# A change to a kernel

A Trainium2 kernel in Tile. Each change is traced through the code before it is run; then its result is given, and at the end why.

## The inputs

From the reference program:

~~~python
D_MODEL = 1024
BATCH = 1
SEQ = 512
DEPTH = 1
CTX_LEN = 256
GRID_W = 64
N_HEADS = 16
N_KV_HEADS = 4
GROUP = N_HEADS // N_KV_HEADS
HEAD_DIM = D_MODEL // N_HEADS
ATTN_WIDTH = N_HEADS * HEAD_DIM
KV_WIDTH = N_KV_HEADS * HEAD_DIM
WINDOW = 128
Q_BLOCK = 128
ROPE_BASE = 10000.0
CONV_WIDTH = D_MODEL
CONV_SIZE = 3
N_EXPERTS = 16
EXPERT_FF = D_MODEL
CAPACITY_FACTOR = 2
N_MOD = 6
IN_WIDTH = ATTN_WIDTH + 2 * KV_WIDTH + 3 * CONV_WIDTH + 2 * D_MODEL
EPS = 1e-6
NEG_INF = -1e30
CHUNK = 64
EXPAND = 2
E_A = EXPAND * D_MODEL // 2
E_B = EXPAND * D_MODEL // 2
A_GROUPS = 8
A_BLOCK = 128
B_GROUPS = 8
CONV_WIDTH_2 = 31
PLE_DIM = 256
NORM_EPS = 1e-6
LN_EPS = 1e-5
N_IN = 3 * E_A + 3 * E_B + 2 * D_MODEL
SPLIT_IDX = [E_A, 2 * E_A, 3 * E_A, 3 * E_A + E_B, 3 * E_A + 2 * E_B,
             3 * E_A + 3 * E_B, 3 * E_A + 3 * E_B + D_MODEL]
_drawn_inputs = setup_inputs
def setup_inputs(seed=0):
    out = dict(first_inputs(seed))
    for name, value in second_inputs(seed + 1).items():
        if name != "x":
            out[name + "_2"] = value
    return out
def setup_inputs(seed=0):
    import zlib
    import numpy as np
    out = dict(_drawn_inputs(seed))
    spreads = {}
    factors = {'ctx': 4.488,
     'b_mod': 2.902,
     'norm1_g': 6.328,
     'attn_sink': 8.0,
     'norm2_g': 28.949,
     'final_norm_g': 2.942,
     'b_in_2': 5.691,
     'a_ln_g_2': 22.746,
     'a_ln_b_2': 56.334,
     'a_bs_2': 8.874,
     'b_conv_b_2': 8.0,
     'b_gn_g_2': 16.178,
     'b_gn_b_2': 43.548,
     'ple_norm_g_2': 38.319,
     'c_ctx': 2.89}
    for name, (base, spread) in spreads.items():
        noise = np.random.default_rng([zlib.crc32(name.encode()), seed]).standard_normal(out[name].shape)
        drawn = base * np.exp(spread * noise) if base else spread * noise
        out[name] = jnp.asarray(drawn.astype(out[name].dtype))
    for name, factor in factors.items():
        out[name] = (out[name] * factor).astype(out[name].dtype)
    return out
~~~

## The kernel

This version passes the check below. Parts that the changes do not touch are left out, as marked.

~~~python
from contextlib import ExitStack
import numpy as np
import concourse.bass as bass
import concourse.tile as tile
from concourse import mybir
from concourse._compat import with_exitstack
F32 = mybir.dt.float32
F32R = mybir.dt.float32r
BF16 = mybir.dt.bfloat16
AF = mybir.ActivationFunctionType
OP = mybir.AluOpType
PSUM = bass.MemoryType.PSUM
T, D, L, HD, NE, CAP = 512, 1024, 256, 64, 16, 64
KT = D // 128
NT = T // 128
NEG = -1e30
def _layout(*parts):
    out, off = {}, 0
    for name, n in parts:
# ... lines 20 to 49 left out
def tile_two_blocks(ctx: ExitStack, tc: tile.TileContext, a, out, dbg=None):
# ... lines 51 to 54 left out
    cp = ctx.enter_context(tc.tile_pool(name="cp", bufs=1))
    bp = ctx.enter_context(tc.tile_pool(name="bp", bufs=10))
    wp = ctx.enter_context(tc.tile_pool(name="wp", bufs=2))
    def big(name, shape, dt=F32):
        return bp.tile([128] + shape, dt, name=name, tag="B")
    def flat(name):
        v = a[name]
        if len(v.shape) > 1:
            names = " ".join(f"d{i}" for i in range(len(v.shape)))
            v = v.rearrange(f"{names} -> ({names})")
        return v
    def rows(name):
        v = flat(name)
        return v.rearrange("(r p) -> r p", p=128), v.shape[0] // 128
# ... lines 69 to 75 left out
    ep = pe_.enter_context(tc.tile_pool(name="ep", bufs=6))
    pa = ExitStack()
    psA = pa.enter_context(tc.tile_pool(name="psA", bufs=6, space=PSUM))
    cur = {"ps": psA}
    def bank(name="pb", shape=(512,), dt=F32):
        return cur["ps"].tile([128] + list(shape), dt, name=name, tag="b")
    def bank2(name="s2"):
        return cur["ps"].tile([128, 1024], F32, name=name, tag="s2", bufs=1)
# ... lines 84 to 90 left out
    vc = ep.tile([16, 128], F32, name="vc", tag="vc", bufs=1)
# ... lines 92 to 94 left out
    xb = [big(f"x{i}", [2, D]) for i in range(2)]
    cb = big("ctx", [2, D])
# ... lines 97 to 102 left out
    col, used = {}, []
    vt_ = big("vrows", [4, 128])
    vt = [vt_[:, i] for i in range(4)]
    loads = []
    for gi, g in enumerate(groups):
        r = 0
        for n in g:
            v, k = rows(n)
            loads.append((vt[gi][r:r + k], v))
            col[n] = (gi, r)
            r += k
        used.append(r)
    cw_rows, _ = rows("b_conv_w_2")
    c1 = 128 - used[1]
    loads += [(vt[1][used[1]:128], cw_rows[0:c1]), (vt[2], cw_rows[c1:c1 + 128]),
# ... lines 118 to 121 left out
    def mod_load(n):
        ws = []
        for half in range(2):
            w = ep.tile([128, 4, 512], F32, name="wm", tag="wm")
            SP.dma_start(out=w, in_=w_mod[half * 512:half * 512 + 512, n * 512:n * 512 + 512]
                         .rearrange("(k p) n -> p k n", p=128))
            ws.append(w)
# ... lines 129 to 131 left out
    cols = [cp.tile([128, 128], F32, name=f"cols{gi}") for gi in range(4)]
    def column(name, i, n=1):
        gi, r = col[name]
        return cols[gi][:, r + i:r + i + n]
    def ctap(tap, ct):
        r = tap * 8 + ct
        gi, r = (1, used[1] + r) if r < c1 else ((2, r - c1) if r < c1 + 128 else (3, r - c1 - 128))
        return cols[gi][:, r:r + 1]
    def brows(tag, name, off=0, n=D, q=None):
        t_ = gp.tile([128, n], F32, name=tag + name, tag=tag)
        (q or POOL).dma_start(out=t_, in_=brow(name, off, n))
        return t_
    mhalf = cp.tile([128, 1], F32, name="mhalf")
    DVE.memset(mhalf, -0.5)
    def power(dst):
        POOL.tensor_tensor(dst, dst, mhalf.to_broadcast(list(dst.shape)), op=OP.pow)
# ... lines 148 to 150 left out
    class Weights:
        def __init__(self, specs, allocs=None):
            self.allocs = {} if allocs is None else allocs
            self.specs, self.raw, self.parts = specs, {}, {}
            self.nd = self.ns = 0
        def load(self, upto):
            while self.nd <= min(upto, len(self.specs) - 1):
                w, c0 = self.specs[self.nd][:2]
                k = w.shape[0] // 128
                raw = wp.tile([128, k, 256], F32, name="wr", tag="wr")
# ... lines 161 to 163 left out
        def begin(self):
            while True:
# ... lines 166 to 169 left out
                raw = self.raw.pop(i)
                if kind != "raw":
                    break
                self.parts[i] = raw
            sh = list(raw.shape[1:])
# ... lines 175 to 179 left out
            self.parts[i] = (hi, lo)
            self.load(i + 2)
            return raw, hi, lo
        def steps(self, i, n=4):
            if i < self.ns or i >= len(self.specs):
                return []
            st = []
            def step(j):
                if not st:
                    st.extend(self.begin())
                raw, hi, lo = st
                k = raw.shape[1] // n
                ks = slice(k * j, k * j + k)
                ACT.activation(hi[:, ks], raw[:, ks], AF.Copy)
                DVE.tensor_sub(lo[:, ks], raw[:, ks], hi[:, ks].bitcast(F32))
            return [lambda j=j: step(j) for j in range(n)]
        def split(self, upto):
            while self.ns <= min(upto, len(self.specs) - 1):
                for f in self.steps(self.ns):
                    f()
        def get(self, i):
            if i not in self.parts and self.specs[i][2:] == ("raw",):
# ... lines 202 to 204 left out
                return self.raw.pop(i)
            self.split(i)
            return self.parts.pop(i)
    class Split:
        def __init__(self, name, n, alloc=None, k=KT):
            alloc = alloc or big
# ... lines 211 to 223 left out
        PE.matmul(ps, ah, bl, start=False, stop=False)
        PE.matmul(ps, al, bh, start=False, stop=last)
    def gemm_ct(ps, w, m, xs, nk=KT):
        wh, wl = w
        ms = slice(m * 128, m * 128 + 128)
        for k in range(nk):
            mm3(ps, wh[:, k, ms], wl[:, k, ms], xs.hi(k), xs.lo(k), k == 0, k == nk - 1)
            yield
    def gemm_tc(ps, w, t, xs, nk=KT):
        wh, wl = w
        ts = slice(t * 128, t * 128 + 128)
        for k in range(nk):
            mm3(ps, xs.hi(k, ts), xs.lo(k, ts), wh[:, k], wl[:, k], k == 0, k == nk - 1)
            if k % 2:
                yield
    def run(gen):
        for _ in gen:
            pass
    RATE = 1.75
    class Filler:
        def __init__(self):
            self.q, self.late, self.acc = [], [], 0.0
        def add(self, gen):
            self.q.append(gen)
        def defer(self, steps, fn):
            self.late.append([steps, fn])
        def tick(self):
            for e in self.late:
                e[0] -= 1
            due = [e for e in self.late if e[0] <= 0]
            self.late = [e for e in self.late if e[0] > 0]
            for e in due:
                e[1]()
        def fill(self, n):
            while n > 0 and self.q:
                try:
                    next(self.q[0])
                    n -= 1
                    self.tick()
                except StopIteration:
                    self.q.pop(0)
        def share(self, rate):
            self.acc += rate
            n = int(self.acc)
            self.acc -= n
            self.fill(n)
        def flush(self):
            while self.late:
                self.late.pop(0)[1]()
        def drain(self):
            self.fill(1e9)
        def run(self, gen):
            for _ in gen:
                self.tick()
    F = Filler()
    p_ = bank()
    PE.transpose(p_[:, :16], vc, ident[:16, :16])
    sT = cp.tile([128, KT, 32], F32, name="sT")
    DVE.memset(sT, 0.0)
    ACT.activation(sT[:, :, 0:2], p_[:, :16].rearrange("p (i k) -> p k i", i=2), AF.Silu)
    modc = cp.tile([128, 48, 2], F32, name="modc")
    def put_cols(gi, n=128):
        p_ = bank()
        PE.transpose(p_[:, :n], vt[gi][:n], ident[:n, :n])
        ACT.activation(cols[gi][:, :n], p_[:, :n], AF.Copy)
    def mod_rows4(n, ws):
        p_ = bank()
        for half in range(2):
            for j in range(4):
                PE.matmul(p_[32 * j:32 * j + 32], sT[:, half * 4 + j, :], ws[half][:, j, :], start=(half == 0),
                          stop=(half == 1), tile_position=(0, 32 * j))
        mr = ep.tile([128, 512], F32, name="mr", tag="mr", bufs=2)
        ACT.activation(mr, p_, AF.Copy)
        return mr
    def mod_cols(n, mr):
        p_ = bank()
        for j in range(4):
            PE.matmul(p_[:, 2 * j:2 * j + 2], mr[:, j * 128:j * 128 + 128], C("sel"), start=True, stop=True)
        DVE.tensor_add(modc[:, 4 * n:4 * n + 4, :], p_[:, 0:8].rearrange("p (a b) -> p a b", b=2),
                       column("b_mod", 4 * n, 4)[:, :, None].to_broadcast([128, 4, 2]))
# ... lines 304 to 310 stand in the diff
        for t in (t0, t0 + 1):
            ACT.activation(bank2("junk"), src6(t), AF.Square, accum_out=ss[:, t:t + 1])
        rstd(rs[:, t0:t0 + 2], ss[:, t0:t0 + 2], D, 1e-6)
        for t in (t0, t0 + 1):
            DVE.tensor_scalar(src6(t), src6(t), rs[:, t:t + 1], None, op0=OP.mult)
    w_in, w_pa1, w_pc1, w_o1 = a["w_in"][0], a["w_proj_attn"][0], a["w_proj_conv"][0], a["w_out"][0]
    specs = [(w_in, 1024), (w_in, 1280), (w_in, 0)]
    mods = [(w_mod, 2048 + 256 * i, "raw") for i in range(16)]
    specs.append(mods.pop(0))
    for g in range(4):
        part = [(w_in, 256 * (g + 1))] if g < 3 else []
        part += [(w_in, 1536 + 256 * g), (w_in, 3584 + 256 * g), (w_in, 2560 + 256 * g)]
        for p_ in part:
            specs.append(p_)
            if mods:
                specs.append(mods.pop(0))
    for j in range(4):
        specs += [(w_in, 4608 + 256 * j), (w_pa1, 256 * j), (w_in, 5632 + 256 * j), (w_pc1, 256 * j)]
    specs += [(w_o1, 0), (w_o1, 256, "b2"), (w_o1, 512), (w_o1, 768, "b2")]
    wallocs = {}
    W = Weights(specs, wallocs)
    ci = [0]
    def nextw():
        i = ci[0]
        ci[0] += 1
        return i, W.get(i)
    W.load(1)
    mws[1] = mod_load(1)
    mws[3] = mod_load(3)
    for d_, v in loads[2:]:
        SP.dma_start(out=d_, in_=v)
    cst2 = cp.tile([128, CL["cmask"].start - nc0], F32, name="cst2", tag="cst2")
    SP.dma_start(out=cst2, in_=a["consts"][:, nc0:CL["cmask"].start])
    sink = cp.tile([128, 16], F32, name="sink")
    SP.dma_start(out=sink, in_=brow("attn_sink", 0, 16))
    wr_ = cp.tile([128, KT, 16], F32, name="wr_")
    SP.dma_start(out=wr_, in_=a["w_router"][0].rearrange("(k p) e -> p k e", p=128))
    identr = cp.tile([128, 128], F32R, name="identr")
    DVE.tensor_copy(identr, ident)
    put_cols(0, 56)
    def xT(k):
        p_ = bank()
        for i in range(4):
            PE.transpose(p_[:, i * 128:i * 128 + 128], src6(i)[:, k * 128:k * 128 + 128], ident)
        if k % 2:
            ACT.activation(xt[k // 4][:, k % 4], p_, AF.Copy)
        else:
            DVE.tensor_copy(xt[k // 4][:, k % 4], p_)
    def cT(k):
        p_ = bank("pb", (2, 256))
        for j in range(2):
            for i in range(2):
                PE.transpose(p_[:, j, i * 128:i * 128 + 128],
                             src6(4 + i)[:, (k + j) * 128:(k + j) * 128 + 128], ident)
        ACT.activation(ct_[:, k:k + 2], p_, AF.Copy)
    for k in range(4):
        xT(k)
    mr = mod_rows4(0, mws[0])
# ... lines 369 to 376 stand in the diff
    mod_cols(2, mr)
    ga1 = cp.tile([128, 8, 2], F32, name="ga1")
    hc = Split("hc", 256)
    hx = Split("hx", 512)
    def gain1(k0):
# ... lines 382 to 391 stand in the diff
    zer = ep.tile([1, 512], BF16, name="zer", tag="zer", bufs=1)
    DVE.memset(zer, 0.0)
    kvc = bank2("kvc")
    kacc, vacc = [bank("ka") for _ in range(2)], [bank("va") for _ in range(2)]
    for p_ in (*kacc, kvc[:, 0:512], *vacc, kvc[:, 512:1024]):
        PE.matmul(p_, zer[:, 0:128], zer, start=True, stop=False)
    kacc.append(kvc[:, 0:512])
    vacc.append(kvc[:, 512:1024])
    def kv_mm(acc, w, k):
        for part, t0, src in ((2, 0, hc), (0, 0, hx), (1, 2, hx)):
            for j in range(2):
                ts = slice((t0 + j) * 128, (t0 + j) * 128 + 128)
                ps = acc[part][:, 256 * j:256 * j + 256]
                for xh, wz in ((src.hi, 0), (src.hi, 1), (src.lo, 0)):
                    PE.matmul(ps, xh(k, ts), w[wz][:, k], start=False, stop=(k == KT - 1 and j == 1 and xh == src.lo))
    def both(k):
        modulated(hc, ct_[:, k], k, 1)
# ... lines 409 to 436 stand in the diff
    def rope(ps, t0):
        r = sp.tile([128, 2, 4, 64], F32, name="rope", tag="rope", bufs=1)
        s = sp.tile([128, 2, 4, 64], F32, name="ropes", tag="ropes", bufs=1)
        pv = ps.rearrange("p t (h d) -> p t h d", d=64)
        cs = C("cos").rearrange("p (t d) -> p t d", d=64)[:, t0:t0 + 2, None, :].to_broadcast([128, 2, 4, 64])
        DVE.tensor_mul(r, pv, cs)
        sn = C("sin").rearrange("p (t h z f) -> p t h z f", h=2, z=2, f=16)
        p5 = ps.rearrange("p t (q h z f) -> p t q h z f", h=2, z=2, f=16)
        s5 = s.rearrange("p t q (h z f) -> p t q h z f", h=2, z=2, f=16)
        for j in range(2):
            for h in range(2):
                DVE.tensor_mul(s5[:, j, :, h], p5[:, j, :, h, ::-1, :],
                               sn[:, t0 + j, None, h].to_broadcast([128, 4, 2, 16]))
        DVE.tensor_add(r, r, s)
        return r
    kT = [kv.tile([128, 2, 768], F32R, name=f"kT{g}", tag=f"kT{g}") for g in range(4)]
    V = kv.tile([128, 6, 256], F32, name="V", tag="V")
    def k_post(part):
        pk = kacc[part].rearrange("p (t c) -> p t c", t=2)
        kst = big("kst", [2, 4, 2, 2, 64], F32R)
        if part == 2:
            kr = sp.tile([128, 2, 4, 64], F32, name="rope", tag="rope", bufs=1)
            DVE.tensor_copy(kr, pk.rearrange("p t (h d) -> p t h d", d=64))
        else:
            kr = rope(pk, 2 * part)
        for j in range(2):
            ACT.activation(kst[:, j, :, 0, 0, :], kr[:, j], AF.Copy)
            DVE.tensor_copy(kst[:, j, :, 0, 1, :], kst[:, j, :, 0, 0, :].bitcast(F32))
            DVE.tensor_sub(kst[:, j, :, 1, 0, :], kr[:, j], kst[:, j, :, 0, 0, :].bitcast(F32))
            DVE.tensor_copy(kst[:, j, :, 1, 1, :], kst[:, j, :, 1, 0, :].bitcast(F32))
        return kst
    def k_T(part, kst):
        for g in range(4):
            p_ = bank("pT", (2, 2, 128), F32R)
            for j in range(2):
                for z in range(2):
                    PE.transpose(p_[:, z, j, :], kst[:, j, g, z].rearrange("p a d -> p (a d)"), identr)
            dst = kT[g][:, :, part * 256:part * 256 + 256].rearrange("p z (j q) -> p z j q", j=2)
            if g % 2:
                DVE.tensor_copy(dst, p_.bitcast(F32))
            else:
# ... lines 478 to 495 stand in the diff
    yT = [big(f"yT{i}", [4, 512]) for i in range(2)]
    qTs = {}
    qdone = [-1]
    def ahead(nxt, step):
        if nxt and step in (6, 8, 10, 12):
            nxt.pop(0)()
    def q_group(g):
        i, w = nextw()
        nxt = W.steps(i + 1)
        qT = big("qT", [4, 512], F32R)
        qTs[g] = qT
        def q_T(tp, qst):
            for hp in range(2):
                p_ = bank("pT", (2, 2, 128), F32R)
                for hh in range(2):
                    for j in range(2):
                        PE.transpose(p_[:, hh, j, :], qst[:, j, 2 * hp + hh].rearrange("p a d -> p (a d)"), identr)
                dst = qT[:, 2 * hp:2 * hp + 2, tp * 256:tp * 256 + 256].rearrange("p i (j q) -> p i j q", j=2)
                ACT.activation(dst, p_.bitcast(F32), AF.Copy)
            if tp:
                qdone[0] = g
        for tp in range(2):
            pq = bank("pq", (2, 256))
            for j in range(2):
                for s, _ in enumerate(gemm_tc(pq[:, j], w, 2 * tp + j, hx)):
                    ahead(nxt, 8 * tp + 4 * j + s)
                    yield
            qr = rope(pq, 2 * tp)
            qst = sp.tile([128, 2, 4, 2, 64], F32R, name="qst", tag="qst", bufs=1)
            ACT.activation(qst[:, :, :, 0, :], qr, AF.Copy)
            DVE.tensor_sub(qst[:, :, :, 1, :], qr, qst[:, :, :, 0, :].bitcast(F32))
            F.defer(9, lambda tp=tp, qst=qst: q_T(tp, qst))
    def ct_chunk(xs, post, hooks=None):
        i, w = nextw()
        nxt = W.steps(i + 1)
        hooks = hooks or {}
        for m in range(2):
            p_ = bank()
            for s, _ in enumerate(gemm_ct(p_, w, m, xs)):
                ahead(nxt, 8 * m + s)
                for h in hooks.get(8 * m + s, ()):
                    h()
                yield
            post(m, p_)
    def mod256(n, pool):
        i, w = nextw()
        p_ = bank("pb", (256,))
        for k in range(KT):
            j = k % 4
            PE.matmul(p_[32 * j:32 * j + 32], sT[:, k, :], w[:, k], start=(k < 4), stop=(k >= 4),
                      tile_position=(0, 32 * j))
        mr = pool.tile([128, 256], F32, name="mr", tag="mr", bufs=1)
        ACT.activation(mr, p_, AF.Copy)
        def rest():
            p_ = bank("pb", (256,))
            c = 16 + 2 * n
            for j in range(2):
                PE.matmul(p_[:, 2 * j:2 * j + 2], mr[:, j * 128:j * 128 + 128], C("sel"), start=True, stop=True)
            DVE.tensor_add(modc[:, c:c + 2, :], p_[:, 0:4].rearrange("p (a b) -> p a b", b=2),
                           column("b_mod", c, 2)[:, :, None].to_broadcast([128, 2, 2]))
        F.defer(7, rest)
        yield
        yield
    def conv_posts(j):
        zt = []
        def post_u(m, p_):
            if not m:
                zt.append(sp.tile([128, 2, 514], F32, name="zs", tag="zs", bufs=1))
                DVE.memset(zt[0][:, :, 0:1], 0.0)
                DVE.memset(zt[0][:, :, 513:514], 0.0)
            zs = zt[0]
            ACT.activation(zs[:, m, 1:513], p_, AF.Copy)
        def post_c(m, p_):
            zs = zt[0]
            ct = 2 * j + m
            y = yT[ct // 4][:, ct % 4]
            DVE.tensor_mul(zs[:, m, 1:513], p_, zs[:, m, 1:513])
            DVE.tensor_scalar(y, zs[:, m, 0:512], column("conv_w", ct), None, op0=OP.mult)
            for tap in (1, 2):
                DVE.scalar_tensor_tensor(y, zs[:, m, tap:tap + 512], column("conv_w", 8 * tap + ct), y,
                                         op0=OP.mult, op1=OP.add)
        def post_b(m, p_):
            y = yT[(2 * j + m) // 4][:, (2 * j + m) % 4]
            DVE.tensor_mul(y, p_, y)
        return post_u, post_c, post_b
    class Block:
        def __init__(self, g, b):
            self.g, self.b = g, b
            self.kb = kb = [t for t in (b - 1, b, b + 1) if 0 <= t < NT]
            self.nl = nl = len(kb) * 128
            self.n = n = nl + 256
            if b == NT - 1:
                self.lo, self.co, self.s0, self.mask = 256, 0, 0, C("mask")[:, 0:512]
                self.keys = [4, 5] + kb
            else:
                self.lo, self.co, self.s0 = 512 - nl, 512, 512 - nl
                self.mask = C("mask")[:, 896 - n:]
                self.keys = kb + [4, 5]
            self.P = []
        def scores(self, i):
            g, kb, nl, n, lo, co = self.g, self.kb, self.nl, self.n, self.lo, self.co
            if not i:
                self.m4 = sp.tile([128, 4], F32, name="m4", tag="m4")
                self.sm = sp.tile([128, 4], F32, name="sm", tag="sm")
            m4, sm = self.m4, self.sm
            s2 = bank2()
            q = qTs[g][:, i, self.b * 128:self.b * 128 + 128]
            for z in range(2):
                PE.matmul(s2[:, lo:lo + nl], q, kT[g][:, z, kb[0] * 128:kb[0] * 128 + nl], start=(z == 0),
                          stop=(z == 1))
            for z in range(2):
                PE.matmul(s2[:, co:co + 256], q, kT[g][:, z, 512:768], start=(z == 0), stop=(z == 1))
            p_ = sp.tile([128, 640], F32, name="P", tag="P", bufs=8)
            self.P.append(p_)
            DVE.tensor_tensor_reduce(p_[:, :n], s2[:, self.s0:self.s0 + n], self.mask, 1.0,
                                     sink8[:, 4 * g + i:4 * g + i + 1], op0=OP.add, op1=OP.max,
                                     accum_out=m4[:, i:i + 1])
            DVE.tensor_scalar(m4[:, i:i + 1], m4[:, i:i + 1], -0.125, None, op0=OP.mult)
            ACT.activation(p_[:, :n], p_[:, :n], AF.Exp, bias=m4[:, i:i + 1], scale=0.125, accum_out=sm[:, i:i + 1])
        def normalize(self):
            g, sm = self.g, self.sm
            e4 = sp.tile([128, 4], F32, name="e4", tag="e4")
            DVE.tensor_add(e4, sink[:, 4 * g:4 * g + 4], self.m4)
            ACT.activation(e4, e4, AF.Exp)
            DVE.tensor_add(sm, sm, e4)
            DVE.reciprocal(sm, sm)
            for i in range(4):
                DVE.tensor_scalar(self.P[i][:, :self.n], self.P[i][:, :self.n], sm[:, i:i + 1], None, op0=OP.mult)
        def values(self):
            g, b, nk = self.g, self.b, self.n // 128
            po = None
            pt = None
            for kk in range(nk + 1):
                last = pt
                if kk < nk:
                    p_ = bank("pT", (4, 128))
                    for i in range(4):
                        PE.transpose(p_[:, i, :], self.P[i][:, kk * 128:kk * 128 + 128], ident)
                    pt = sp.tile([128, 2, 2, 128], F32, name="PT", tag="PT", bufs=2)
                    ACT.activation(pt, p_.rearrange("p (i h) q -> p i h q", h=2), AF.Copy)
                yield
                if kk:
                    po = po or bank("po", (2, 128))
                    vi = self.keys[kk - 1]
                    for h in range(2):
                        PE.matmul(po[64 * h:64 * h + 64], V[:, vi, g * 64:g * 64 + 64], last[:, :, h, :],
                                  start=(kk == 1), stop=(kk == nk), tile_position=(0, 64 * h))
            ACT.activation(oT[g // 2][:, 2 * (g % 2):2 * (g % 2) + 2, b * 128:b * 128 + 128], po, AF.Copy)
    def order():
        n = 1
        yield mod256(0, sp)
        for g in range(4):
            if g < 3:
                yield q_group(g + 1)
                yield mod256(n, sp)
                n += 1
            for post in conv_posts(g):
                yield ct_chunk(hx, post)
                if n < 16:
# ... lines 655 to 662 stand in the diff
    blocks = [Block(g, b) for g in range(4) for b in range(4)] + [None]
    old = None
    for n, new in enumerate(blocks):
        vals = old.values() if old else iter(())
        if new:
            while qdone[0] < new.g:
                F.fill(1)
        for i in range(5):
            if new and i < 4:
                new.scores(i)
            F.share(RATE)
            if new and i == 3:
                new.normalize()
            next(vals, None)
            F.share(RATE)
        for _ in vals:
            pass
        old = new
    F.drain()
    F.flush()
    pa.close()
    kvp.close()
    gp = ctx.enter_context(tc.tile_pool(name="gp", bufs=1, reuse_waits="tile"))
    pq2 = ExitStack()
    bp2 = pq2.enter_context(tc.tile_pool(name="bp2", bufs=6, reuse_waits="tile"))
    tp = pq2.enter_context(tc.tile_pool(name="tp", bufs=4, reuse_waits="tile"))
    pb = ExitStack()
    cur["ps"] = pb.enter_context(tc.tile_pool(name="psB", bufs=8, space=PSUM, reuse_waits="tile"))
    def big2(name, shape, dt=F32):
        return bp2.tile([128] + shape, dt, name=name, tag="B2")
    def tmp(name="t", shape=(512,), dt=F32):
        return tp.tile([128] + list(shape), dt, name=name, tag="t")
    one = gp.tile([128, 128], F32, name="one")
    DVE.memset(one, 1.0)
    def spread(dst, cols_, tmp_):
        for n in range(2):
            d_ = tmp_()
            DVE.tensor_mul(d_.rearrange("p (a b) -> p a b", b=128), ident[:, None, :].to_broadcast([128, 4, 128]),
                           cols_[:, 4 * n:4 * n + 4, None].to_broadcast([128, 4, 128]))
            p_ = bank()
            PE.matmul(p_, one, d_, start=True, stop=True)
            ACT.activation(dst[:, n * 512:n * 512 + 512], p_, AF.Copy)
    def gate_rows(tag, c):
        g_ = gp.tile([128, D], F32, name=tag, tag=tag)
        spread(g_, modc[:, c:c + 8, 0], tmp)
        return g_
    os_ = Split("os", 512, big2)
    ys_ = Split("ys", 512)
    mg_ = []
    def bigm(name, shape, dt):
        mg_.append(0)
        return (big2 if len(mg_) in (1, 3) else big)(name, shape, dt)
    mg = Split("mg", 512, bigm)
    wallocs["b2"] = lambda sh: (big2("wbh", sh, F32R), big2("wbl", sh, F32R))
    puts = [(lambda k=k: os_.put(k, oT[k // 4][:, k % 4])) for k in range(KT)]
    puts += [(lambda k=k: ys_.put(k, yT[k // 4][:, k % 4])) for k in range(KT)]
    grow = []
    for j in range(4):
        sg = {}
        def gate(m, p_):
            sg[m] = tmp("sg")
            ACT.activation(sg[m], p_, AF.Sigmoid)
        def proj_a(m, p_):
            DVE.tensor_mul(sg[m], p_, sg[m])
            sg[m + 2] = sg[m]
        def proj_c(m, p_):
            DVE.tensor_mul(sg[m], p_, sg[m])
            DVE.tensor_add(sg[m], sg[m], sg[m + 2])
            mg.put(2 * j + m, sg[m])
        for q, (xs, post) in enumerate(((hx, gate), (os_, proj_a), (hx, gate), (ys_, proj_c))):
            hooks = {}
            if j == 0 and q == 0:
                hooks = {3 + k: [puts[k]] for k in range(8)}
            if j == 0 and q == 2:
                hooks = {3 + k: [puts[8 + k]] for k in range(8)}
            if q == 0 and j in (1, 2):
                hooks = {4: [lambda: grow.append(gate_rows("g1b" if j == 1 else "g2b", 16 if j == 1 else 40))]}
            if j == 3 and q == 3:
                i0 = ci[0] + 1
                hooks = {14: [lambda: W.split(i0 + 1)]}
            run(ct_chunk(xs, post, hooks))
    g1b, g2b = grow
    xr = [big(f"xr{i}", [2, D]) for i in range(2)]
    W.load(len(specs) - 2)
# ... lines 747 to 763 left out
    xn = [big(f"xn{z}", [NT, D], BF16) for z in range(3)]
# ... lines 765 to 771 left out
    def small(name, n):
        return cp.tile([128, n], F32, name=name, tag=name, bufs=2)
# ... lines 774 to 777 left out
    def half_T(t, n):
# ... lines 779 to 782 left out
        xTs[t] = tmp("xT", (4, 128))
# ... lines 784 to 825 left out
    def eload(tags):
        for tag in tags.split():
            i = len(etiles)
            if i < len(elist):
                w, e, q = elist[i]
                t_ = epools[tag].tile([128, 2, D], F32, name="ew", tag=tag)
                SP.dma_start(out=t_, in_=wmats[w][e][256 * q:256 * q + 256].rearrange("(k p) n -> p k n", p=128))
                etiles.append((t_, tag))
    def gemm_x1(t, n, ws, hooks):
        p_ = None
        st = 0
        cut = t == NT - 1 and n
        for c in range(2):
            p_ = bank() if cut or not c else p_
            for _ in gemm_tc(p_[:, c * 256:c * 256 + 256], ws[c], t, mg):
                for h in hooks.get(st, ()):
                    h()
                st += 1
# ... lines 844 to 848 left out
    for n in range(2):
        ws = [nextw()[1], nextw()[1]]
        for t in range(NT):
            hooks = {}
            if last:
                lt, ln = last
                hooks = {3: [lambda: half_T(lt, ln)], 5: [lambda: half_mm(lt, ln)]}
                if n and t:
                    hooks[5].append(lambda: xparts1(lt))
# ... lines 858 to 860 left out
            else:
                hooks = {0: [lambda: W.split(ci[0])], 3: [router_prep]}
            if n == 0 and t == 1:
                hooks[1] = [lambda: W.split(ci[0] + 1), lambda: eload("B B B wr wr B2 B2 wh wl wh wl B2 B2 B2 B2")]
# ... lines 865 to 875 left out
    psC = pc.enter_context(tc.tile_pool(name="psC", bufs=2, space=PSUM, reuse_waits="tile"))
    cur["ps"] = psC
    def bank3(name):
        return psC.tile([128, 2, 512], F32, name=name, tag="s2", bufs=3)
# ... lines 880 to 890 left out
    G = big("G", [NT, NE, 64], BF16)
# ... lines 892 to 905 left out
    xe = big("xe", [2, KT, 128])
# ... lines 907 to 933 left out
    def slots_T(i):
        if not i:
            GT.extend(big(f"GT{i}", [4, 512], F32R) for i in range(2))
# ... lines 937 to 970 left out
    for p in range(8):
# ... lines 972 to 1014 left out
        if p == 7:
            rows2 = big("rows2", [2, D])
            spread(rows2[:, 1], column("b_in_2", 8, 8), tmp)
            DVE.tensor_mul(rows2[:, 0], fng, fng)
        py = bank3("py")
        pair_gemm(py, i0 + 16, lambda k, e: hb[:, 1, k * 128 + 64 * e:k * 128 + 64 * e + 64], side)
        ybuf[p] = big("yb", [2, D], F32R)
# ... lines 1022 to 1029 left out
    cv = ctx.enter_context(tc.tile_pool(name="cv", bufs=9, reuse_waits="tile"))
    bp3 = ctx.enter_context(tc.tile_pool(name="bp3", bufs=4, reuse_waits="tile"))
    tq = ctx.enter_context(tc.tile_pool(name="tq", bufs=3, reuse_waits="tile"))
    cur["ps"] = ctx.enter_context(tc.tile_pool(name="psD", bufs=8, space=PSUM, reuse_waits="tile"))
    def big3(name, shape, dt=F32):
        return bp3.tile([128] + shape, dt, name=name, tag="B3")
    def tm(name="t", shape=(512,)):
        return tq.tile([128] + list(shape), F32, name=name, tag="t")
# ... lines 1038 to 1052 left out
    W = Weights(specs, {"mx": lambda sh: (big3("wxh", sh, F32R), big("wxl", sh, F32R))})
# ... lines 1054 to 1058 left out
    W.load(1)
# ... lines 1060 to 1071 left out
    st = gp.tile([128, NT, 4, 6], F32, name="st")
    mv = cp.tile([128, NT, 2], F32, name="mv")
    v = [big(f"v{i}", [2, D]) for i in range(2)]
    def v_chunk(j):
        i, w = nextw()
        nxt = W.steps(i + 1)
        for tp_ in range(2):
            p_ = bank("pv", (2, 256))
            for jj in range(2):
                for s, _ in enumerate(gemm_tc(p_[:, jj], w, 2 * tp_ + jj, h2)):
# ... lines 1082 to 1086 left out
            for jj in range(2):
                DVE.bn_stats(st[:, 2 * tp_ + jj, j], v[tp_][:, jj, 256 * j:256 * j + 256])
# ... lines 1089 to 1108 left out
    dp = ctx.enter_context(tc.tile_pool(name="dp", bufs=1, space=bass.MemoryType.DRAM))
    pw_d = dp.tile([128, NT, D], F32, name="pw_d")
    psp = big("psp", [2, NT, 256], F32R)
    wph = big("wph", [2, D], F32R)
    pTp = big("pTp", [2, 2, 512], F32R)
    wpo = big("wpo", [2, D], F32R)
# ... lines 1115 to 1135 left out
    ws0 = W.steps(0)
    gv = v_chunk(0)
    def vsteps(n):
        for _ in range(n):
# ... lines 1140 to 1157 left out
    ws0.pop(0)()
    ws0.pop(0)()
# ... lines 1160 to 1162 left out
    ws0.pop(0)()
    ws0.pop(0)()
# ... lines 1165 to 1189 left out
    def bg(n):
        while n > 0 and BG:
            BG.pop(0)()
            n -= 1
    bgf = [0.0]
    def run_bg(gen, rate):
        for _ in gen:
# ... lines 1197 to 1206 left out
        def f():
            if k == 0:
                co[ct] = cv.tile([128, 512], F32, name="co", tag="cv")
                DVE.tensor_scalar(co[ct], cin[ct][:, 0:512], ctap(0, ct), column("b_conv_b_2", ct), op0=OP.mult,
                                  op1=OP.add)
            else:
                DVE.scalar_tensor_tensor(co[ct], cin[ct][:, k:k + 512], ctap(k, ct), co[ct], op0=OP.mult, op1=OP.add)
# ... lines 1214 to 1222 left out
    def gn_var(ct):
        PE.matmul(pvar[:32], strip[:, 31 - ct:63 - ct], sqs.pop(ct), start=(ct == 0), stop=(ct == 7))
    def conv_bg(ct):
        for k in range(31):
            BG.append(conv_tap(ct, k))
            if ct and k == 6:
                BG.append(lambda: gn_center(ct - 1))
            if ct and k == 10:
                BG.append(lambda: gn_var(ct - 1))
# ... lines 1232 to 1249 left out
    for t in range(NT):
        DVE.bn_aggr(mv[:, t], st[:, t].rearrange("p a b -> p (a b)"))
# ... lines 1252 to 1256 left out
    def mix(names):
        n = [0]
        def f(name, shape, dt=F32):
            n[0] += 1
            return (big3 if names[n[0] - 1] else big)(name, shape, dt)
# ... lines 1262 to 1264 left out
    for j in range(4):
# ... lines 1266 to 1268 left out
        def mixed(m):
# ... lines 1270 to 1274 left out
            t_ = tm()
            tv = t_.rearrange("p (n i) -> p n i", n=4)
            DVE.scalar_tensor_tensor(tv, pm, column("a_ln_g_2", ct),
                                     wsT[:, 1, ct][:, None, :].to_broadcast([128, 4, 128]), op0=OP.mult, op1=OP.add)
            DVE.tensor_mul(u_, u_, t_)
        def post_z(m, p_):
            ct = 2 * j + m
            t_ = tm()
            ACT.activation(t_, p_, AF.Silu, bias=column("b_in_2", (ZA0 // 128) + ct))
            DVE.tensor_mul(t_, t_, ug[:, ct % 4])
            ya.put(ct, t_)
        run_bg(ct_chunk(h2, post_u), 0.55)
        run_bg(ct_chunk(h2, post_z, {3: [lambda: mixed(0)], 6: [lambda: mixed(1)]}), 0.55)
    ma = [big(f"ma{i}", [4, 512]) for i in range(2)]
# ... lines 1289 to 1313 left out
    for j in range(4):
# ... lines 1315 to 1320 left out
        def post_zb(m, p_):
            ct = 2 * j + m
            t_ = tm()
            ACT.activation(t_, p_, AF.Silu, bias=column("b_in_2", (ZB0 // 128) + ct))
            if j == 0:
                hn(m)
            DVE.tensor_mul(t_, t_, co[ct])
            yb.put(ct, t_)
# ... lines 1329 to 1354 left out
    def take2():
        i0 = ci[0]
        ci[0] += 2
        ws = [W.get(i0), W.get(i0 + 1)]
        W.load(i0 + 3)
        return ws
    x3r = {}
    def norm3(t):
# ... lines 1363 to 1365 left out
        x3r[t] = [cv.tile([128, 512], F32, name="x3r", tag="cv") for _ in range(2)]
# ... lines 1367 to 1379 left out
    def walk(gen, hooks):
        st, p_ = 0, None
        for p_ in gen:
            for h in hooks.get(st, ()):
                h()
            st += 1
        return p_
    ws = take2()
    for t in range(NT):
        post_x3(t, 0, walk(gemm_n(m2, 0, t, ws), {1: [lambda: W.split(ci[0] + 1)]} if t == 1 else {}))
    ws = take2()
    for t in range(NT):
        hooks = {}
        if t == 1:
            hooks[1] = [lambda: W.split(ci[0])]
# ... lines 1395 to 1401 left out
    pwt = [big(f"pw{i}", [2, D]) for i in range(2)]
# ... lines 1403 to 1407 left out
    def post_x4(t, n, p_):
        t_ = tm()
        ACT.activation(t_, p_, AF.Sigmoid)
        DVE.tensor_mul(t_, pwt[t // 2][:, t % 2, half(n)], t_)
        DVE.tensor_add(xrow(t, half(n)), t_, xrow(t, half(n)))
# ... lines 1413 to 1421 left out
    for t in range(NT):
# ... lines 1423 to 1425 left out
        if t == 1:
            hooks[2] = [lambda: put_x3(3)]
            hooks[4] = [lambda: W.split(ci[0])]
        if t == 2:
            hooks[4] = [lambda: W.split(ci[0] + 1)]
# ... lines 1431 to 1440 left out
def kernel(**inputs):
# ... lines 1442 to 1446 left out
    aps = {n: nc.dram_tensor(n, v.shape, mybir.dt.from_np(v.dtype), kind="ExternalInput").ap()
# ... lines 1448 to 1453 left out
~~~

## The check

Each version is built for the chip and then run in the instruction-level simulator with its race detector on. The run must end, and the outputs must be finite and agree with the reference within bounds. A version can fail by a data race, a semaphore race, a deadlock, NaN or inf, wrong values, a read of memory that it has not written, or a refusal by the build. The simulator fills memory that was never written with NaN and refuses most reads of bytes that still belong to an earlier tile. Tile gives a tile its slot at its first write; tiles of one tag take their slots in the order in which the code first writes them, while other ready work may be reordered; a deadlock over slots is found when the kernel is built.

## Change 1, to the kernel above

~~~diff
--- before.py
+++ after.py
@@ -304,7 +304,7 @@
     ss = cp.tile([128, 6], F32, name="ss")
     rs = cp.tile([128, 6], F32, name="rs")
     xt = [big(f"xt{i}", [4, 512]) for i in range(2)]
-    ct_ = big("ctxT", [8, 256])
+    ct_ = ep.tile([128, 8, 256], F32, name="ctxT", tag="ctxT", bufs=1)
     def src6(t):
         return xb[t // 2][:, t % 2] if t < 4 else cb[:, t - 4]
     for t0 in (0, 2, 4):
@@ -369,8 +369,6 @@
     cT(0)
     cT(2)
     mod_cols(0, mr)
-    for k in range(4, 8):
-        xT(k)
     mr = mod_rows4(2, mws[2])
     cT(4)
     cT(6)
@@ -382,10 +380,10 @@
         ks = slice(k0, k0 + 4)
         DVE.tensor_scalar(ga1[:, ks], modc[:, 8 + k0:12 + k0, :], 1.0, None, op0=OP.add)
         DVE.tensor_mul(ga1[:, ks], ga1[:, ks], column("norm1_g", k0, 4)[:, :, None].to_broadcast([128, 4, 2]))
-    full = big("full", [4, 512])
+    full = ep.tile([128, 2, 512], F32, name="full", tag="full", bufs=1)
     def modulated(dst, t_, k, i):
         sc, sh = ga1[:, k, i:i + 1], modc[:, k, i:i + 1]
-        l = full[:, k % 4, 0:t_.shape[-1]]
+        l = full[:, k % 2, 0:t_.shape[-1]]
         ACT.activation(dst.hi(k), t_, AF.Identity, bias=sh, scale=sc)
         DVE.tensor_scalar(l, t_, sc, sh, op0=OP.mult, op1=OP.add)
         DVE.tensor_sub(dst.lo(k), l, dst.hi(k).bitcast(F32))
@@ -409,28 +407,39 @@
         modulated(hx, xt[k // 4][:, k % 4], k, 0)
     st = W.steps(0)
     st.pop(0)()
+    wk = W.parts[0]
+    gain1(0)
+    both(0)
+    kv_mm(kacc, wk, 0)
     st.pop(0)()
-    st += W.steps(1)
-    gain1(0)
-    for k in range(4):
-        both(k)
-    for i in (2, 2, 0, 0, 0, 0):
-        st.pop(i)()
-    _, wk = nextw()
-    _, wv = nextw()
-    for k in range(4):
-        kv_mm(kacc, wk, k)
+    xT(4)
+    both(1)
+    st1 = W.steps(1)
+    st1.pop(0)()
+    wv = W.parts[1]
+    xT(5)
+    kv_mm(kacc, wk, 1)
+    kv_mm(vacc, wv, 0)
+    both(2)
+    st1.pop(0)()
+    xT(6)
+    kv_mm(kacc, wk, 2)
+    kv_mm(vacc, wv, 1)
+    both(3)
+    xT(7)
+    for f in st + st1:
+        f()
     mr = mod_rows4(1, mws[1])
-    kv_mm(vacc, wv, 0)
+    kv_mm(kacc, wk, 3)
     mod_cols(1, mr)
-    kv_mm(vacc, wv, 1)
+    kv_mm(vacc, wv, 2)
     mr = mod_rows4(3, mws[3])
-    kv_mm(vacc, wv, 2)
+    kv_mm(vacc, wv, 3)
     mod_cols(3, mr)
     gain1(4)
     for k in range(4, 8):
         both(k)
-    kv_mm(vacc, wv, 3)
+    nextw(), nextw()
     pe_.close()
     kv = kvp.enter_context(tc.tile_pool(name="kv", bufs=1, reuse_waits="tile"))
     sp = pa.enter_context(tc.tile_pool(name="spA", bufs=2, reuse_waits="tile"))
@@ -478,18 +487,19 @@
                 ACT.activation(dst, p_.bitcast(F32), AF.Copy)
     for k in range(4, 8):
         kv_mm(kacc, wk, k)
-    kst = [k_post(2)]
+        if k == 4:
+            kv_mm(vacc, wv, k)
     W.split(2)
-    for k in range(4, 8):
+    kst = [k_post(2), k_post(0)]
+    for k in range(5, 8):
         kv_mm(vacc, wv, k)
-    kst.append(k_post(0))
     for part in (2, 0, 1):
         ACT.activation(V[:, 2 * part:2 * part + 2, :], vacc[part], AF.Copy)
-    k_T(2, kst[0])
     kst.append(k_post(1))
     W.load(3)
-    for gi in range(4):
-        put_cols(gi, 128 if gi else used[0])
+    def columns():
+        for gi in range(4):
+            put_cols(gi, 128 if gi else used[0])
     sink8 = cp.tile([128, 16], F32, name="sink8")
     DVE.tensor_scalar(sink8, sink, 8.0, None, op0=OP.mult)
     oT = [big(f"oT{i}", [4, 512]) for i in range(2)]
@@ -655,8 +665,10 @@
                     yield mod256(n, sp)
                 n += 1
     todo = list(order())
-    F.defer(3, lambda: k_T(0, kst[1]))
-    F.defer(10, lambda: k_T(1, kst[2]))
+    F.defer(2, lambda: k_T(2, kst[0]))
+    F.defer(4, columns)
+    F.defer(7, lambda: k_T(0, kst[1]))
+    F.defer(11, lambda: k_T(1, kst[2]))
     F.run(q_group(0))
     for it in todo:
         F.add(it)
~~~

### Trace

1. The hunks, in order.
   - `ct_` moves from tag "B" in `bp` to tag "ctxT" in `ep` (8 x 256 x 4 = 8192 bytes).
   - The early loop `xT(4..7)` goes.
   - `full` moves from "B" to `ep` with 2 rows (4096 bytes), indexed `k % 2`.
   - The `both`/`kv_mm`/weight-split sequence is interleaved anew. It takes `W.parts[0]` and `W.parts[1]` directly, and the two `nextw()` come last.
   - After `pe_.close()`, `kv_mm(vacc, wv, 4)` comes early, and `W.split(2)` precedes `k_post(2)` and `k_post(0)`.
   - `put_cols` becomes `columns`.
   - `k_T(2)` and `columns` join the deferred list, at 2, 4, 7 and 11.

2. Do `wk` and `wv` exist when taken? The first `st.pop(0)()` runs `step(0)`, which finds its inner `st` empty and calls `begin()`, which sets `self.parts[i] = (hi, lo)`. So `W.parts[0]` is present. `st1 = W.steps(1)` is formed after one `begin`. If `ns` is 1 by then, the guard `i < self.ns` is false and the list has four steps; its first pop fills `parts[1]`. The lines that advance `ns` are left out, but `get` and `split` rely on it advancing once per begun spec. At the end `nextw(), nextw()` pop entries 0 and 1, with `split` finding nothing to do, and `ci[0]` becomes 2 as before.

3. Is each weight slice written before it is read? With 8 k-rows and n=4, step j covers rows 2j and 2j+1.
   - `kv_mm(kacc, wk, 0)` follows step 0 (rows 0, 1).
   - The second `st.pop(0)()` gives rows 2, 3, so kacc 1, 2 and 3 are covered.
   - `st1` step 0 precedes vacc 0 and 1; its step 1 precedes vacc 2 and 3.
   - `for f in st + st1` runs steps 2 and 3 of both, giving rows 4 to 7 before the k = 4 matmuls.
   No matmul meets an unwritten row.

4. Is each k summed once? For kacc: 0, 1, 2, 3, then 4 to 7 in the loop. For vacc: 0, 1, 2, 3, then 4 under `if k == 4`, then 5, 6, 7. Each appears once, and k = 7 is last in both, so `stop` falls on the last matmul. The zeroing matmuls with `start=True` come earlier. The two sums use different banks, including the halves of `kvc` (512 fp32 = one bank each). The Trainium skill's PSUM page says a first matmul clears bits only in the bank it writes, so transposes and `mod_rows4` in other banks leave these sums alone.

5. Are the inputs of `both(k)` ready? `both(0..3)` read `ct_` rows from `cT(0)` and `cT(2)`, `xt[0]` from `xT(0..3)`, `ga1` rows 0 to 3 from `gain1(0)` (after `mod_cols(2, mr)`), and `modc` 0 to 3 from `mod_cols(0, mr)`. `both(4..7)` read `xt[1]`, written by `xT(4)` to `xT(7)` above them, with `mod_cols(1)`, `mod_cols(3)` and `gain1(4)` emitted first. Every kv_mm(k) follows both(k): kacc 3 comes after `both(3)`, vacc 3 too.

6. Does `k % 2` in `full` overwrite a live row? Each `l` is written by `tensor_scalar` and read by the next `tensor_sub`, both on DVE. The next write to that row is a later DVE operation on the same tile, which Tile orders. No reader outlives its pair.

7. Could the "B" slots deadlock, with ten of them? First writes in order: x0, x1, ctx, vrows, xt0, hc.hi, hc.lo, hx.hi0, hx.lo0, then xt1 at `xT(4)`: ten. This takes `Split` to use 8 KiB tiles, since its body is left out. hx.hi1 and hx.lo1 first appear in `both(4)`. By then ctx is finished with `cT(6)` and x0, x1 with `xT(7)`, all emitted earlier and waiting on nothing later. So the moved `xT` calls do not hold a slot that their own successors need.

8. Next the three `kst`. Still live are vrows (now until `columns`), hc (2) and hx (4): seven. x0, x1, ctx gave three slots, two went to hx; xt0 ends with `both(3)` and xt1 with `both(7)`. Three `kst` make exactly ten. The third, in `k_post(1)`, has a slot without any deferred release. Then hc ends with the last `kv_mm`, vrows at tick 4, and the `kst` at ticks 2, 7 and 11. qT comes after that: its first write is in `q_T`, deferred 9 from after the eighth yield, so beyond the 16 ticks of `F.run`. No cycle.

9. Weights: `W.split(2)` needs a third hi/lo pair; the allocation lines are left out. `eload` names tags "wh" and "wl", consistent with two slots each. The wk pair's last reader is kacc k = 7, emitted before `W.split(2)`, and those PE matmuls wait on neither the split nor `k_post`. A wr slot for spec 2 waits on raw0's four steps. Those steps use no later SP load. No loop here.

10. PSUM slots: kacc and vacc hold four of the six "b" slots, so `xT(4..7)` and `mod_rows4` alternate on two. Each is emptied by an ACT or DVE copy that needs no later bank. `k_post(2)` reads the first bank of `kvc` while PE may write the second. The collision rule in the skill is per bank and quadrant, so those differ. Before `F.run`, `k_post` and the `V` copies read out all four, so `k_T`, `columns` and `pq` have enough slots.

11. Does anything read `cols` before the deferred `columns`? `norm1_g` and `b_mod` come from the early `put_cols(0, 56)`: 48 + 8 columns, the ones `gain1` and `mod_cols` use. Other `column` users, in `conv_posts` and `mod256`, enter through `todo`, after `F.run`. Tick 4 lies within it, so the bytes are there.

12. Are `kT` parts ready for `scores`? `gemm_tc` yields 4 times per call, 4 calls, 16 ticks; all three `k_T` run by tick 11. `kst` is [part 2, part 0, part 1], and the lambdas take 0, 1, 2 for parts 2, 0, 1. They match.

13. Space in `ep`: wm 49152, vc 512, mr 4096, zer 1024, ctxT 8192, full 4096, total 67072 bytes. The later kv plus spA occupancy in the same region: kT 24576, V 6144, rope and ropes 4096, qst 4096, mr 1024, zs 4112, P 20480, PT 4096, total 68624 plus small tiles. So the visible `ep` peak stays below a peak that already fits. Tiles of `ep` on left-out lines could use the margin of about 1.5 KiB; none is seen.

14. Lifetime at `pe_.close()`: the last readers of `ct_` and `full` are in `both(7)`, emitted before it.

15. Weighing: no fault was found. The riskiest new access is `kv_mm` reading partly split `wk` and `wv`; it is closed by `ks = slice(k * j, k * j + k)` with the steps popped ahead of each k. What remains is the slot count of exactly ten and the unseen allocations in `ep`. The forecast is a pass.

Verdict before the run: it passes the check (chance of passing: 86 in 100).

### Result

The version passed the check.

## Why change 1 passed

A near version deadlocked:

~~~text
DeadlockException: Deadlock detected!
Tile xt1_110 (needed by I-314, InstTensorCopy from kernel.py::358) is waiting for a slot of tag 'B' of pool 'bp' (bufs=10); all of that tag's slots are held by ctxT_111, full_261, hch0_255, hcl0_256, hxh0_257, hxl0_259, vrows_83, x0_77, x1_78, xt0_109.
Tile wr_277 (needed by I-278, InstDMACopy from kernel.py::161) is waiting for a slot of tag 'wr' (without tag= or offset=, a tile's tag is its name) of pool 'wp' (bufs=2); all of that tag's slots are held by wr_136, wr_138.
If the tiles on a line above must be live at the same time, raise bufs= for their tag or give some of them another tag.
  line 1462, in kernel: with tile.TileContext(nc) as tc:
~~~

From that version to this one:

~~~diff
--- before.py
+++ after.py
@@ -305,5 +305,5 @@
     rs = cp.tile([128, 6], F32, name="rs")
     xt = [big(f"xt{i}", [4, 512]) for i in range(2)]
-    ct_ = big("ctxT", [8, 256])
+    ct_ = ep.tile([128, 8, 256], F32, name="ctxT", tag="ctxT", bufs=1)
     def src6(t):
         return xb[t // 2][:, t % 2] if t < 4 else cb[:, t - 4]
@@ -381,8 +381,8 @@
         DVE.tensor_scalar(ga1[:, ks], modc[:, 8 + k0:12 + k0, :], 1.0, None, op0=OP.add)
         DVE.tensor_mul(ga1[:, ks], ga1[:, ks], column("norm1_g", k0, 4)[:, :, None].to_broadcast([128, 4, 2]))
-    full = big("full", [4, 512])
+    full = ep.tile([128, 2, 512], F32, name="full", tag="full", bufs=1)
     def modulated(dst, t_, k, i):
         sc, sh = ga1[:, k, i:i + 1], modc[:, k, i:i + 1]
-        l = full[:, k % 4, 0:t_.shape[-1]]
+        l = full[:, k % 2, 0:t_.shape[-1]]
         ACT.activation(dst.hi(k), t_, AF.Identity, bias=sh, scale=sc)
         DVE.tensor_scalar(l, t_, sc, sh, op0=OP.mult, op1=OP.add)
~~~

The change most easily breaks on the ten slots of tag "B" in pool `bp`, because `xT(4)` to `xT(7)` moved behind the first `both` calls. `xT(4)` is the first writer of `xt[1]`, and until `xT(7)` is done `src6(i)` keeps x0 and x1 alive.

In the near version ctxT and full also have tag "B". Its message lists the ten holders when xt1_110 asks: ctxT, full, hch0, hcl0, hxh0, hxl0, vrows, x0, x1 and xt0. ctx has already been released. x0 and x1 wait for the very transposes whose copy needs xt1. The others also have readers written later, such as `both(2)` and `kv_mm`, and `columns` for vrows. Hence the cycle. The wr_277 line is likely a consequence.

The lines `ct_ = ep.tile(... tag="ctxT", bufs=1)` and `full = ep.tile(... tag="full", bufs=1)` take two holders out. Eight remain, so xt1 is the ninth, or the tenth if ctx still counts. After `xT(7)` x0 and x1 free slots for the second hx tiles, first written in `both(4)`.

The rule that tiles of one tag get slots in the order of first writes comes from the section "The check"; the count comes from the message. Two rows of `full` suffice because each row's `tensor_sub` is written before the row's next writer.

On a chip. No chip run of this version is shown, and a pass in the simulator leaves that open.

The trace in hindsight. The forecast was right. Step 7 decided it: it lists ten first writes ending with xt1 at `xT(4)` and notes that the second hx tiles wait only for readers written earlier. The near version's message bears out its assumption of one tile each for hc.hi and hc.lo (hch0, hcl0).

Recounted: 67072 bytes in step 13 for `ep`, 68624 for the later pools, and seven live tiles plus three `kst` in step 8.

Steps 2 and 9 rested on left-out lines for `ns` and the hi/lo slots, step 11 on the unseen order of `groups`, and step 13 on unseen `ep` tiles and on the pools sharing a region. The pass settles that this version builds and that its values agree, not each of these assumptions by itself.

To carry over. A tile's first write moved later in a kernel: count the tiles of its tag that are live at the new place, and check that each slot it may need is freed by readers written before it, or by later ones that do not wait for it or for work behind it; tiles given to another pool change that count.
